# A change to a kernel

A Trainium2 kernel in raw Bass. Each change is traced through the code before it is run; then its result is given, and at the end why.

## The inputs

From the reference program:

~~~python
D_MODEL = 1024
BATCH = 1
SEQ = 1024
DEPTH = 1
N_MEM = 256
D_MIX = D_MODEL
RET_WIDTH = D_MIX // 2
RET_HEADS = 4
RET_HEAD_DIM = RET_WIDTH // RET_HEADS
POOL_WIDTH = D_MIX - RET_WIDTH
POOL_WINDOWS = (2, 4, 8, 16)
POOL_GROUP = POOL_WIDTH // len(POOL_WINDOWS)
IN_COLS = 4 * RET_WIDTH + POOL_WIDTH
CHUNK = 128
ROPE_BASE = 10000.0
XA_HEADS = 4
XA_HEAD_DIM = D_MODEL // XA_HEADS
D_FF = ((8 * D_MODEL // 3 + 255) // 256) * 256
CONV_WIDTH = 3
EPS = 1e-6
DEPTH_2 = 2
N_A_LAYERS = DEPTH_2 // 2
N_B_LAYERS = DEPTH_2 - N_A_LAYERS
HEAD_DIM = 128
GDN_HEADS = D_MODEL // HEAD_DIM
GDN_DK = HEAD_DIM
GDN_DV = HEAD_DIM
GDN_WIDTH = GDN_HEADS * HEAD_DIM
CONV_K = 4
CHUNK_2 = 64
FOX_HEADS = D_MODEL // HEAD_DIM
FOX_WIDTH = FOX_HEADS * HEAD_DIM
Q_BLOCK = 128
_drawn_inputs = setup_inputs
def setup_inputs(seed=0):
    out = dict(first_inputs(seed))
    for name, value in second_inputs(seed + 1).items():
        if name != "x":
            out[name + "_2"] = value
    return out
def setup_inputs(seed=0):
    import zlib
    import numpy as np
    out = dict(_drawn_inputs(seed))
    spreads = {}
    factors = {'ret_gn_g': 5.262,
     'xa_norm_g': 8.0,
     'mem_norm_g': 8.0,
     'ffn_norm_g': 3.037,
     'ffn_conv_b': 6.038,
     'kv_k_norm_2': 3.038,
     'fox_q_norm_2': 4.098}
    for name, (base, spread) in spreads.items():
        noise = np.random.default_rng([zlib.crc32(name.encode()), seed]).standard_normal(out[name].shape)
        drawn = base * np.exp(spread * noise) if base else spread * noise
        out[name] = __import__('jax').numpy.asarray(drawn.astype(out[name].dtype))
    for name, factor in factors.items():
        out[name] = (out[name] * factor).astype(out[name].dtype)
    return out
~~~

## The kernel

This version passes the check below. Parts that the changes do not touch are left out, as marked.

~~~python
import math
from contextlib import ExitStack
import numpy as np
import concourse.bass as bass
from concourse import mybir
F32 = mybir.dt.float32
F32R = mybir.dt.float32r
I32 = mybir.dt.int32
ALU = mybir.AluOpType
ACT = mybir.ActivationFunctionType
AX_X = mybir.AxisListType.X
P = 128
S = 1024
D = 1024
KT = D // P
HALF = 512
# ... lines 17 to 19 left out
RET_HEADS, RET_DH = 4, 128
XA_HEADS, XA_DH = 4, 256
POOL_WINDOWS = (16, 8, 4, 2)
PAD = 16
# ... lines 24 to 29 left out
LEVELS = (16, 32, 64)
BLK = 16
MASKED = 1e30
T_RET = 0
T_WOUT = T_RET + 4 * RET_HEADS + len(POOL_WINDOWS)
MIX_OUT = [("x", 0), ("x", 1), ("x", 2)]
# ... lines 36 to 38 left out
T_XQ = T_WOUT + len(MIX_OUT)
T_XO = T_XQ + KT
T_FF = T_XO + KT
T_GDN = T_FF + 2 * PAIRS + 2 * FF_STEPS
T_GO = T_GDN + 4 * GDN_HEADS
T_FOX = T_GO + KT
# ... lines 45 to 47 left out
    turn = [n_a] + list(range(n_a)) + list(range(n_a + 1, KT))
# ... lines 49 to 57 left out
    at = {slab: i for i, slab in enumerate(order + [(m, KT - 1) for m in FINAL])}
# ... lines 59 to 72 left out
EV_RET, EV_MEM = 0, T_WOUT
EV_XQ = EV_MEM + 2 * KT
# ... lines 75 to 122 left out
def build(nc, w_stream, x_t, mem_t, positions, vecs, rows, small_w, pool_w, consts, x_spill, c_rows, out):
    ctx = ExitStack()
    with ctx:
        def sb(name, shape, dt=F32):
            return ctx.enter_context(nc.sbuf_tensor(name, shape, dt))
        def sem(name):
            return ctx.enter_context(nc.semaphore(name))
        raw = [sb(f"w_raw{i}", [P, KT, P]) for i in range(2)]
        whi = [sb(f"w_hi{i}", [P, KT, P], F32R) for i in range(2)]
        wlo = [sb(f"w_lo{i}", [P, KT, P], F32R) for i in range(2)]
# ... lines 133 to 148 left out
        hhi = sb("h_hi", [P, KT, S], F32R)
        hlo = sb("h_lo", [P, KT, S], F32R)
        xres = sb("xres", [P, KT, S])
# ... lines 152 to 159 left out
        with nc.sbuf_tensor("yt", [P, KT, S], F32) as yt:
            pass
        with nc.sbuf_tensor("memx", [P, KT, N_MEM], F32) as memx, \
                nc.sbuf_tensor("mem_hi", [P, KT, N_MEM], F32R) as mem_hi, \
                nc.sbuf_tensor("mem_lo", [P, KT, N_MEM], F32R) as mem_lo, \
                nc.sbuf_tensor("w_hi2", [P, KT, P], F32R) as w_hi2, nc.sbuf_tensor("w_lo2", [P, KT, P], F32R) as w_lo2:
# ... lines 166 to 172 stand in the diff
                nc.sbuf_tensor("act_lo", [P, 4, S], F32R) as act_lo:
            pass
        X = xres[:, :, :].rearrange("p k s -> p (k s)")
# ... lines 176 to 180 left out
        AT, MT, TI, TT, V_RAW = [X[:, G0 + i * S:G0 + (i + 1) * S] for i in range(5)]
        XB = X[:, G0 + 5 * S:G0 + 5 * S + HALF]
        K_NORM, Q_NORM, R_K, R_Q, BETA_RK, BETA_RK2, DECAY_RK = range(7)
# ... lines 184 to 186 left out
        B_MT, B_TT, B_PROD = blocks[:, 0:SQ_PAD], blocks[:, SQ_PAD:2 * SQ_PAD], blocks[:, 2 * SQ_PAD:]
# ... lines 188 to 205 left out
        W_POOL = PAD + S
# ... lines 207 to 209 left out
        gp = [ctx.enter_context(nc.psum_tensor(f"gemm{i}", [P, S], F32)) for i in range(2)]
        ps = [ctx.enter_context(nc.psum_tensor(f"small{i}", [P, S], F32)) for i in range(2)]
        pa, pb = ps[0][:, :], ps[1][:, :]
# ... lines 213 to 215 left out
        def vc(name, i):
            return vec[:, VEC_AT[name] + i:VEC_AT[name] + i + 1]
# ... lines 218 to 229 left out
        w_gained, w_hi_done, w_split = sem("w_gained"), sem("w_hi_done"), sem("w_split")
        small_step, small_split = sem("small_step"), sem("small_split")
        eps_set = sem("eps_set")
        pe_slot = sem("pe_slot")
        tile_out, tile_added = sem("tile_out"), sem("tile_added")
# ... lines 235 to 239 left out
        h_hi_done, h_lo_done = sem("h_hi_done"), sem("h_lo_done")
        h_free = sem("h_free")
# ... lines 242 to 258 left out
        gd_conv, gd_silu, gd_ktok, gd_root = sem("gd_conv"), sem("gd_silu"), sem("gd_ktok"), sem("gd_root")
# ... lines 260 to 267 left out
        gd_kdec, v_turned, gd_vb = sem("gd_kdec"), sem("v_turned"), sem("gd_vb")
        gd_cols, y_summed, gd_o = sem("gd_cols"), sem("y_summed"), sem("gd_o")
        inv_turn, inv_tt = sem("inv_turn"), sem("inv_tt")
# ... lines 271 to 279 left out
        fx_rstd, fx_wide, fx_recip = sem("fx_rstd"), sem("fx_wide"), sem("fx_recip")
# ... lines 281 to 287 stand in the diff
        Y_GDN, Y_FOX = RET, RET + GDN
        PLANES_ZERO = 32
        F_MM, F_OUT, F_E, F_READY = 2, 2, 2, 1
# ... lines 291 to 296 stand in the diff
        SUM_PE = 4
        SQ_FIN, SQ_FOX, SQ_FP = KT * NFIN, KT * NFOX, KT * (NFP + 1)
# ... lines 299 to 311 stand in the diff
            return s + RISE.get(w, 0) % 3
# ... lines 313 to 345 left out
        def _(sp):
# ... lines 347 to 403 left out
            for n, runs in enumerate(FO_PIECES):
                t = T_FO + n
                sp.wait_ge(w_split, t - 1)
# ... lines 407 to 409 left out
            for k in range(KT):
                sp.wait_ge(tile_added, 3 * KT + k + 1)
                sp.dma_start(out[k][:, half(0)], xres[:, k, half(0)]).then_inc(stored, 16)
        @block.gpsimd
        def _(pool):
            nc.gpsimd.memset(unit_col[:, :], 1.0).then_inc(eps_set, 1)
# ... lines 416 to 426 stand in the diff
            split_slot(0, 0, 1)
            split_slot(1, 1, 1)
# ... lines 429 to 441 left out
            for c, width in ((0, N_AB), (N_AB, FOX)):
                nc.gpsimd.tensor_tensor(small_hl[:, :, 2 * c + width:2 * (c + width)], small_raw[:, :, c:c + width],
                                        small_hl[:, :, 2 * c:2 * c + width].bitcast(F32), ALU.subtract).then_inc(small_split, 1)
            def split_pair(i):
                for s in range(2):
                    pool.wait_ge(pe_slot, 2 * i + s - 1)
                    split_slot(2 * i + s, s, i + 1)
            split_slot(2, 0, 2, W_LAUNCH)
            pool.wait_ge(pe_slot, 2)
# ... lines 451 to 457 stand in the diff
                elif i == 2:
# ... lines 459 to 466 stand in the diff
                gain = vec[:, VEC_AT[name]:VEC_AT[name] + KT].rearrange("p (k a) -> p k a", a=1)
                pool.wait_ge(w_loaded[s], 32 * i + 16 * (t // 2 + 1))
                nc.gpsimd.tensor_tensor(raw[s][:, :, :], raw[s][:, :, :], gain.broadcast_to([P, KT, P]),
                                        ALU.mult).then_inc(w_gained, 1)
                pool.wait_ge(w_gained, 4 * i + (j + 1))
                pool.wait_ge(pe_slot, 4 * i + (t - 1))
                nc.gpsimd.tensor_tensor(whi[s][:, :, :], raw[s][:, :, :], unit, ALU.mult).then_inc(w_hi_done, 1)
                pool.wait_ge(w_hi_done, 4 * i + (t + 1))
                nc.gpsimd.tensor_tensor(wlo[s][:, :, :], raw[s][:, :, :], whi[s][:, :, :].bitcast(F32),
                                        ALU.subtract).then_inc(w_split, 1)
# ... lines 477 to 496 left out
        def _(pe):
            mm = nc.tensor.matmul
            def dot3(dst, w_hi, w_lo, a_hi, a_lo, first, last):
                mm(dst, w_hi, a_hi, start=first, stop=False)
                mm(dst, w_hi, a_lo, start=False, stop=False)
                return mm(dst, w_lo, a_hi, start=False, stop=last)
            def gemm_tile(t, b, a_hi, a_lo, width, fresh=None, among=None, s0=0, held=None, frees=False):
                d = b if held is None else held
                pe.wait_ge(w_split, t + 1)
                for k in range(KT):
                    if fresh is not None:
                        pe.wait_ge(h_lo_done, KT * fresh + k + 1)
                    for c in range(0, width, HALF):
                        w = min(HALF, width)
                        last = dot3(gp[b][:, c:c + w], whi[d][:, k, :], wlo[d][:, k, :],
                                    a_hi[:, k, c:c + w], a_lo[:, k, c:c + w], k == 0, k == KT - 1)
                        if k == KT - 1 and c + w == width:
                            last.then_inc(pe_slot, 1)
                        elif frees and c + w == width:
# ... lines 516 to 542 stand in the diff
            def last_groups(t0, prod, m, n_k=KT - 1):
                for k in range(n_k, KT):
                    pe.wait_ge(h_lo_done, KT * prod + k + 1)
                    for c in range(0, S, HALF):
                        last = dot3(gp[m][:, c:c + HALF], whi[m][:, k, :], wlo[m][:, k, :], hhi[:, k, c:c + HALF],
                                    hlo[:, k, c:c + HALF], False, k == KT - 1)
                last.then_inc(pe_slot, 1)
# ... lines 550 to 641 left out
            def turn8(dst, src, done):
                for n in range(NB):
                    last = nc.tensor.transpose(ck(dst, n), ck(src, n), ident)
                last.then_inc(done, 1)
            def ret_head(g, s):
                q, k = yt[:, g, :], H[:, g % 2, :]
                if s == 0:
                    pe.wait_ge(roped, 2 * g + 2)
                    if g:
                        pe.wait_ge(y_done, g)
                    turn8(pa, k, ret_turned)
                    pe.wait_ge(tile_out, 4 * g + 3)
                    turn8(pb, V_FEAT, ret_turned)
                if s == 3:
                    pe.wait_ge(ret_kz, g + 1)
                    for n in range(NB):
                        last = mm(ck(pa, n), ck(k, n), ck(q, n), start=True, stop=True)
                    last.then_inc(ret_scores, 1)
                if s == 5:
                    pe.wait_ge(ret_v, g + 1)
                    for n in range(NB - 1):
                        last = mm(ck(pb, n), ck(K_TOK, n), ck(V_TOK, n), start=True, stop=True)
                    last.then_inc(ret_kv, 1)
                if s == 12:
                    pe.wait_ge(ret_probs, g + 1)
                    pe.wait_ge(ret_states, g + 1)
                    for n in range(NB):
                        last = mm(ck(pa, n), ck(P_TOK, n), ck(V_TOK, n), start=True, stop=(n == 0))
                        if n:
                            last = mm(ck(pa, n), ck(N[:, 0, :], n), ck(STATES, n), start=False, stop=True)
                    last.then_inc(ret_out, 1)
                if s == (24 if g < RET - 1 else 22):
                    pe.wait_ge(y_scaled, g + 1)
                    turn8(pb, N[:, 1, :], y_wide)
# ... lines 676 to 682 left out
            def ret_among(w):
                def at(s):
# ... lines 685 to 687 left out
                        token_sums(pa[:, 0:NB], N[:, 2, :]).then_inc(norm_mm, 1)
# ... lines 689 to 698 stand in the diff
            for w in range(RET + 1):
                among = ret_among(w)
                if w == 0:
                    gemm_pair(T_RET, hhi, hlo, HMIX, among)
# ... lines 703 to 706 left out
            def pool_last(s):
                if s == 19:
                    pool_product(3)
            pe.wait_ge(tile_out, T_WOUT - 1)
            for i, (kind, m) in enumerate(MIX_OUT):
                t = T_WOUT + i
                if i >= 2:
                    kind_out, m_out = MIX_OUT[i - 2]
                    if kind_out == "x":
                        pe.wait_ge(tile_added, m_out + 1)
# ... lines 717 to 723 stand in the diff
                    gemm_tile(t, t % 2, hhi, hlo, S, held=MIX_HELD[i])
                else:
                    gemm_tile(t, t % 2, mem_hi, mem_lo, N_MEM, HMEM if m == 0 else None, held=MIX_HELD[i])
# ... lines 727 to 778 left out
            for w in range(XA_HEADS + 1):
                among = xa_among(w)
                if w < XA_HEADS:
# ... lines 782 to 794 stand in the diff
                    pe.wait_ge(tile_added, KT + m - 1)
# ... lines 796 to 802 stand in the diff
                    gemm_tile(6 * i + (T_FF - 2 + q), q % 2, hhi, hlo, S)
            def down_at(i, b, t0):
                for a in range(2):
                    t = t0 + a
                    pe.wait_ge(w_split, t + 1)
                    for q in range(4):
# ... lines 809 to 813 left out
                        for k in range(2):
                            for c in range(2):
                                last = dot3(ps[m % 2][:, c * HALF:(c + 1) * HALF], whi[a][:, 2 * q + k, :], wlo[a][:, 2 * q + k, :],
# ... lines 817 to 823 stand in the diff
                    token_sums(pa[:, 0:NB], N[:, 2, :]).then_inc(norm_mm, 1)
# ... lines 825 to 834 stand in the diff
            up_at(2)
            down_at(1, 1, T_FF + 14)
            with pe.Fori(1, FF_STEPS // 2) as r:
# ... lines 838 to 888 left out
            NL = len(LEVELS)
# ... lines 890 to 905 left out
            def gdn_front(h, s):
# ... lines 907 to 928 left out
                if s == at + 4:
                    pe.wait_ge(gd_silu, 3 * h + 2)
# ... lines 931 to 936 left out
                if s == at + 8:
# ... lines 938 to 954 stand in the diff
                            if l < NL - 1:
                                last = mm(pa[:, n * 64:n * 64 + 64], ck(MT, n), even(ck(TI, n), b), start=True, stop=True)
                            else:
# ... lines 958 to 964 stand in the diff
                        else:
                            pe.wait_ge(tt_in, 16 * (g + 1))
                        for n in range(NB):
# ... lines 968 to 981 stand in the diff
                        else:
                            pe.wait_ge(gd_attn, g + 1)
# ... lines 984 to 991 stand in the diff
# ... lines 992 to 1014 left out
            for w in range(GDN + 1):
                among = gdn_among(w)
# ... lines 1017 to 1142 left out
        def _(act):
# ... lines 1144 to 1251 left out
            for w in range(RET + 1):
                g, h = w - 1, w
                for s in range(65):
# ... lines 1255 to 1267 left out
                    if w == RET and s in POOL_AT:
                        pool_scaled(POOL_AT.index(s))
                    if w == RET and s in (50, 52, 54, 56):
# ... lines 1271 to 1276 stand in the diff
                            act.wait_ge(ret_kv, g)
                        A(K_TOK, pa, ACT.Copy, scale=cn("zeta", g, 1)).then_inc(ret_kz, 1)
                    if s == 12:
# ... lines 1280 to 1283 left out
                        if w == RET:
                            for k in range(5):
                                act.dma_start(xres[:, k, :], x_t[k]).then_inc(x_loaded[k], 16)
# ... lines 1287 to 1310 left out
            for i, (kind, m) in enumerate(MIX_OUT):
                if kind == "x":
                    act.wait_ge(tile_added, m + 1)
                    square(NXA, m, xres[:, m, :])
                else:
                    if i > w_last:
                        act.wait_ge(pe_slot, T_WOUT + w_last + 1)
                        for k in range(2 * (i - w_last - 1), 2 * (i - w_last)):
                            hi_gained(k)
                    dst = Nf[:, m * N_MEM:(m + 1) * N_MEM] if m < KT else \
# ... lines 1321 to 1327 stand in the diff
            for w in range(XA_HEADS + 1):
                g, h = w - 1, w
                for s in range(33):
                    if h < XA_HEADS and s in (16, 32):
# ... lines 1332 to 1336 left out
                    if w == 0 and s == 18:
# ... lines 1338 to 1345 stand in the diff
                    u = 2 * g + f
# ... lines 1347 to 1364 left out
            for k in range(KT - 2, KT):
# ... lines 1366 to 1374 stand in the diff
                square(NFF, m, xres[:, m, :])
            act.wait_ge(norm_mm, NFF + 1)
# ... lines 1377 to 1379 left out
            def up(i, b):
                for j in range(2):
                    act.wait_ge(ff_conv, 4 * i + (2 * j + 1))
                    A(H[:, 2 * j, :], H[:, 2 * j, :], ACT.Silu).then_inc(ff_gate, 1)
                    if j == 0 and not (isinstance(i, int) and i < 2):
                        act.wait_ge(pe_slot, 6 * i + (T_FF - 2))
# ... lines 1386 to 1437 left out
            NL = len(LEVELS)
# ... lines 1439 to 1450 left out
            def hi_y(k):
                if k < KT - 1:
                    act.wait_ge(h_free, FREE_GO + k + 1)
                else:
                    act.wait_ge(pe_slot, T_GO)
                act.wait_ge(y_done, Y_GDN + k + 1)
                A(hhi[:, k, :], yt[:, k, :], ACT.Copy).then_inc(h_hi_done, 1)
# ... lines 1458 to 1493 left out
            def head_root(h, i):
                act.wait_ge(gd_ss, 3 * h + (2 if i == K_NORM else 3))
# ... lines 1496 to 1504 stand in the diff
                        last = A(ck(N[:, 2, :], n), ck(N[:, 3, :], n), ACT.Copy, scale=by_head[:, g % 2, DECAY_RK, n:n + 1])
# ... lines 1506 to 1522 stand in the diff
                at = chain_at(w)
# ... lines 1524 to 1593 left out
            def hi_y(k):
                act.wait_ge(h_free, FREE_FO + k + 1)
                act.wait_ge(fx_y, 2 * k + 2)
                A(hhi[:, k, :], yt[:, k, :], ACT.Copy).then_inc(h_hi_done, 1)
# ... lines 1598 to 1706 left out
        def _(dve):
# ... lines 1708 to 1714 left out
            def add_square(j, k):
                n = KT * j + k
                wide = j != NMEM
                ssq = H[:, 0, :] if j == NXA else N[:, 2, :] if wide else H[:, 1, 0:N_MEM]
                src = squares(j, k)
                dve.wait_ge(sq_ready, n + 1)
                if k == 0:
                    if j:
                        dve.wait_ge(norm_mm, j)
                    V.tensor_copy(ssq, src).then_inc(sq_added, 1)
                else:
                    dve.wait_ge(sq_added, n)
                    V.tensor_tensor(ssq, ssq, src, ALU.add).then_inc(sq_added, 1)
# ... lines 1728 to 1732 left out
            def lo_part(p, k, src, dst_hi, dst_lo):
                dve.wait_ge(h_hi_done, KT * p + k + 1)
                V.tensor_tensor(dst_lo[:, k, :], src, dst_hi[:, k, :].bitcast(F32), ALU.subtract).then_inc(h_lo_done, 1)
# ... lines 1736 to 1802 left out
            def ret_head(g, s):
                if s == 0:
                    dve.wait_ge(ret_turned, 2 * g + 2)
                    if g:
                        dve.wait_ge(ret_out, g)
                    V.tensor_tensor(chunks(V_TOK), chunks(pb), by_token(chunks(pb), R_H), ALU.mult).then_inc(ret_v, 1)
                if s == 3:
                    dve.wait_ge(ret_scores, g + 1)
                    settle()
                    V.tensor_tensor(chunks(P_TOK), chunks(pa), over(cn("dmat", g), NB), ALU.mult).then_inc(ret_probs, 1)
                if s == 5:
                    dve.wait_ge(ret_kv, g + 1)
                    for n in range(NB - 1):
                        if n == 0:
                            done(V.tensor_copy(ck(STATES, 1), ck(pb, 0)))
                        else:
                            settle()
                            last = V.scalar_tensor_tensor(ck(STATES, n + 1), ck(STATES, n), RET_DECAY[g], ck(pb, n), ALU.mult, ALU.add)
                            if n < NB - 2:
                                done(last)
                    last.then_inc(ret_states, 1)
                if s == 14:
                    dve.wait_ge(y_squared, g + 1)
                    V.tensor_reduce(R_O, chunks(N[:, 1, :]), AX_X, ALU.add).then_inc(y_summed, 1)
                if s == 16:
                    dve.wait_ge(y_root, g + 1)
                    V.reciprocal(R_O, R_O).then_inc(y_rstd, 1)
                if s == (26 if g < RET - 1 else 20):
                    dve.wait_ge(y_wide, g + 1)
# ... lines 1832 to 1844 stand in the diff
                    settle()
                    src, dst = dst, (POOL_C if dst is POOL_B else POOL_B)
                    step *= 2
                if j:
                    dve.wait_ge(pool_mm, j)
                else:
                    dve.wait_ge(y_wide, RET)
                done(V.scalar_tensor_tensor(POOLED[:, PAD:], src[:, 2 * PAD:], 1.0 / win, POOL_U[:, 2 * PAD:], ALU.mult, ALU.subtract))
                done(V.tensor_tensor(POOLED[:, 0:PAD], src[:, PAD:2 * PAD], cn("pool_rcnt", j, PAD), ALU.mult))
                settle()
                V.tensor_tensor(POOLED[:, 0:PAD], POOLED[:, 0:PAD], POOL_U[:, PAD:2 * PAD], ALU.subtract).then_inc(pool_in, 1)
            for w in range(RET + 1):
# ... lines 1857 to 1863 stand in the diff
                        t = T_RET + 4 * h + 3
                        dve.wait_ge(pe_slot, t + 1)
# ... lines 1866 to 1868 left out
                        V.tensor_tensor(H[:, 2 + h % 2, :], gp[t % 2][:, :], WIDE_MIX, ALU.mult).then_inc(tile_out, 1)
                    if w == RET and s == 13:
                        dve.wait_ge(ret_out, RET)
                        dve.wait_ge(roped, 2 * RET)
                        V.memset(POOL_U[:, 0:PAD], 0.0)
# ... lines 1874 to 1879 stand in the diff
                                lo_part(HRET, k, yt[:, k, :], hhi, hlo)
                        pool(s // 16 - 1, POOL_WINDOWS[s // 16 - 1])
            for k in range(4, KT):
                lo_part(HRET, k, yt[:, k, :], hhi, hlo)
            for k in range(KT):
                add_square(NMEM, k)
            def add_x(i, m):
# ... lines 1887 to 1892 stand in the diff
            dve.wait_ge(h_lo_done, KT * (HMEM + 1))
# ... lines 1894 to 1901 stand in the diff
                                       ALU.subtract).then_inc(h_lo_done, 1)
            add_square(NXA, KT - 1)
# ... lines 1904 to 1907 left out
# ... lines 1908 to 1915 stand in the diff
# ... lines 1916 to 1920 left out
                    if w and s % 16 == 3:
# ... lines 1922 to 1926 left out
# ... lines 1927 to 1944 stand in the diff
            dve.wait_ge(sq_added, KT * (NFF + 1))
            V.memset(Nf[:, 0:2], 0.0)
            V.memset(Nf[:, FP:FP + 2], 0.0).then_inc(pads_zero, 1)
            def conv(i, j, v, cols, t_down=None):
# ... lines 1949 to 1952 left out
                if isinstance(i, int) and i == 0:
                    dve.wait_ge(pe_slot, T_FF + q + 1)
# ... lines 1955 to 2126 left out
            def block_inverses(h):
# ... lines 2128 to 2148 left out
                for b in (4, 8):
                    n, cube, shape = BLK // (2 * b), b * b * b, [N_BLK, b, b, b]
                    part = B_W[:, 0:n * b * b].rearrange("p (a i j) -> p a i j", i=b, j=b)
                    for left, right, dst in ((sub(B_MT, b, 0, b), sub(B_TT, b, b, b), part),
# ... lines 2153 to 2159 left out
                        for a in range(n):
                            prod = B_PROD[:, a * cube:(a + 1) * cube].rearrange("p (i j k) -> p i j k", j=b, k=b)
# ... lines 2162 to 2183 left out
            def gdn_front(h, s):
# ... lines 2185 to 2223 left out
                if s == at + 10:
                    block_inverses(h)
                    dve.wait_ge(gd_sq, 3 * h + 3)
                    token_totals(by_head[:, h % 2, Q_NORM, :], pa).then_inc(gd_ss, 1)
            def gdn_back(g, w, s):
                if s in (1, 3, 5):
                    tap(g, 2, (5 - s) // 2)
# ... lines 2231 to 2237 stand in the diff
                            V.tensor_copy(XB[64:P, :], pa[64:P, 0:HALF]).then_inc(inv_x, 1)
                            continue
# ... lines 2240 to 2252 stand in the diff
                if s >= at and (s - at) // 3 < NB:
# ... lines 2254 to 2585 left out
~~~

## The check

Each version is built for the chip and then run in the instruction-level simulator with its race detector on. The run must end, and the outputs must be finite and agree with the reference within bounds. A version can fail by a data race, a semaphore race, a deadlock, NaN or inf, wrong values, a read of memory that it has not written, or a refusal by the build. The simulator fills memory that was never written with NaN and refuses most reads of bytes that still belong to an earlier tile.

## Change 1, to the kernel above

~~~diff
--- before.py
+++ after.py
@@ -166,7 +166,7 @@
             pass
         whi.append(w_hi2)
         wlo.append(w_lo2)
-        W_LAUNCH, W_MIXED = len(whi), len(whi) + 1
+        W_MEM, W_LAUNCH, W_MIXED = len(whi) - 1, len(whi), len(whi) + 1
         whi.extend([w_hi3, w_hi4])
         wlo.extend([w_lo3, w_lo4])
         with nc.sbuf_tensor("act_hi", [P, 4, S], F32R) as act_hi, \
@@ -281,7 +281,7 @@
         out_ready = sem("out_ready")
         RET, GDN, FOX = RET_HEADS, GDN_HEADS, FOX_HEADS
         NMIX, NMEM, NXA, NFF, NFIN, NGDN, NGP, NFOX, NFP = range(9)
-        FREE_GO, FREE_FO = KT - 1, 2 * (KT - 1)
+        FREE_XO, FREE_FF, FREE_GO, FREE_FO = [i * (KT - 1) for i in range(1, 5)]
         S_MIX, S_FF, S_GDN, S_GP, S_FOX, S_FP = range(6)
         W_MIX, W_FF, W_GDN, W_FIN, W_GP, W_FOX, W_FP = range(7)
         HMIX, HRET, HMEM, HXA, HXO, HFF, HGDN, HGO, HFOX, HFO = range(10)
@@ -291,6 +291,7 @@
         C_MM, C_MOVED = 2, 16
         MIX_HELD = [0, W_MIXED] + [i % 3 for i in range(2, len(MIX_OUT))]
         XO_EARLY = 2 * 2 * (KT - 2)
+        XO_SPLITS = [(XA_HEADS - 1, 20), (XA_HEADS - 1, 22), (XA_HEADS - 1, 24), (XA_HEADS - 1, 26), (XA_HEADS, 0), (XA_HEADS, 1)]
         N_GROUPS = 2 * KT * (KT - 1)
         OUT_POOL = 5
         POOL_AT = (36, 46, 60)
@@ -299,13 +300,17 @@
         ACC = {0: H[:, 2, :], 1: H[:, 3, :]}
         FO_FROM, FO_TO = 4, 67
         GO_FROM, GO_TO = 1, 62
+        RET_LAG = {1: 7}
+        def xo_groups(s):
+            return 2 + (XO_EARLY - 2) * s // 31 if s >= 0 else 0
         def go_groups(w, s):
             return N_GROUPS * min(max(s - GO_FROM, 0), GO_TO - GO_FROM) // (GO_TO - GO_FROM) if w == GDN else 0
         RISE = {1: 3, 2: 2, 3: 1}
+        LEVEL_SLOTS = 3
         def level_at(w):
-            return 6 + RISE.get(w, 0)
+            return 9 + RISE.get(w, 0)
         def chain_at(w):
-            return level_at(w) + 4 * len(LEVELS)
+            return level_at(w) + LEVEL_SLOTS * len(LEVELS)
         def front_at(w):
             return chain_at(w) + 3 * NB if w else 45
         def beside(w, s):
@@ -416,11 +421,15 @@
             nc.gpsimd.memset(eps[:, :], EPS).then_inc(eps_set, 1)
             pool.dma_start(vec[:, :], vecs).then_inc(vec_loaded, 16)
             unit = unit_col[:, 0:1].rearrange("p (a b) -> p a b", a=1).broadcast_to([P, KT, P])
-            def split_slot(t, s, turn, into=None):
-                d = s if into is None else into
+            def hi_slot(t, s, turn, d):
                 pool.wait_ge(w_loaded[s], 16 * turn)
                 nc.gpsimd.tensor_tensor(whi[d][:, :, :], raw[s][:, :, :], unit, ALU.mult).then_inc(w_hi_done, 1)
+            def split_slot(t, s, turn, into=None, behind=False):
+                d = s if into is None else into
+                hi_slot(t, s, turn, d)
                 pool.wait_ge(w_hi_done, t + 1)
+                if behind:
+                    pool.wait_ge(w_split, t)
                 nc.gpsimd.tensor_tensor(wlo[d][:, :, :], raw[s][:, :, :], whi[d][:, :, :].bitcast(F32),
                                         ALU.subtract).then_inc(w_split, 1)
             pool.wait_ge(eps_set, 2)
@@ -451,7 +460,7 @@
             split_slot(3, 1, 2)
             with pool.Fori(2, T_WOUT // 2) as i:
                 split_pair(i)
-            for i in range(len(MIX_OUT)):
+            for i, (kind, m) in enumerate(MIX_OUT):
                 t = T_WOUT + i
                 if i == 1:
                     pool.wait_ge(y_done, RET)
@@ -459,8 +468,18 @@
                     pool.wait_ge(h_lo_done, KT * (HRET + 1))
                 else:
                     pool.wait_ge(pe_slot, t - 1 if i < 1 else t - 2)
-                split_slot(t, t % 2, t // 2 + 1, MIX_HELD[i])
-            with pool.Fori(T_XQ // 2, T_FOX // 2) as i:
+                if kind == "x":
+                    split_slot(t, t % 2, t // 2 + 1, MIX_HELD[i], i > 0)
+                else:
+                    hi_slot(t, t % 2, t // 2 + 1, MIX_HELD[i])
+            pool.wait_ge(w_split, T_XQ)
+            with pool.Fori(T_XQ // 2, T_FF // 2 + 1) as i:
+                split_pair(i)
+            pool.wait_ge(h_lo_done, KT * (HXO + 1))
+            split_slot(T_FF + 2, 0, T_FF // 2 + 2, W_MEM)
+            pool.wait_ge(pe_slot, T_FF + 2)
+            split_slot(T_FF + 3, 1, T_FF // 2 + 2)
+            with pool.Fori(T_FF // 2 + 2, T_FOX // 2) as i:
                 split_pair(i)
             def fox_slot(i, j):
                 t, s, name = T_FOX + j, j % 2, ("kv_g", "fox_g", "kv_g", "fox_g")[j]
@@ -516,27 +535,29 @@
                             last.then_inc(h_free, 1)
                         if among is not None:
                             among(s0 + 2 * k + c // HALF)
-            def gemm_pair(t, a_hi, a_lo, fresh, among=None, held=(0, 1), second_out=None):
-                for k in range(KT):
+            def gemm_pair(t, a_hi, a_lo, fresh, among=None, held=(0, 1), second=None):
+                n = 0
+                for k, b in [(k, b) for k in range(KT - 2) for b in range(2)] + [(k, b) for b in range(2) for k in (KT - 2, KT - 1)]:
                     pe.wait_ge(h_lo_done, KT * fresh + k + 1)
-                    for b in range(2):
-                        if k == 0:
-                            pe.wait_ge(w_split, t + b + 1)
-                            if b and second_out is not None:
-                                pe.wait_ge(tile_out, second_out)
-                        for c in range(2):
-                            at = slice(c * HALF, (c + 1) * HALF)
-                            d = held[b]
-                            last = dot3(gp[b][:, at], whi[d][:, k, :], wlo[d][:, k, :], a_hi[:, k, at], a_lo[:, k, at],
-                                        k == 0, k == KT - 1)
-                            if k == KT - 1 and c:
-                                last.then_inc(pe_slot, 1)
-                            if among is not None:
-                                among(4 * k + 2 * b + c)
-            def early_group(t0, prod, i, n_k=KT - 1):
+                    if k == 0:
+                        pe.wait_ge(w_split, t + b + 1)
+                        if b and second is not None:
+                            pe.wait_ge(*second)
+                    for c in range(2):
+                        at = slice(c * HALF, (c + 1) * HALF)
+                        d = held[b]
+                        last = dot3(gp[b][:, at], whi[d][:, k, :], wlo[d][:, k, :], a_hi[:, k, at], a_lo[:, k, at],
+                                    k == 0, k == KT - 1)
+                        if k == KT - 1 and c:
+                            last.then_inc(pe_slot, 1)
+                        if among is not None:
+                            among(n)
+                        n += 1
+            def early_group(t0, prod, i, n_k, out):
                 m, k, c = i // (2 * n_k), i % (2 * n_k) // 2, i % 2 * HALF
                 if k == c == 0:
                     pe.wait_ge(w_split, t0 + m + 1)
+                    pe.wait_ge(tile_out, out + m)
                 pe.wait_ge(h_lo_done, KT * prod + k + 1)
                 dot3(gp[m][:, c:c + HALF], whi[m][:, k, :], wlo[m][:, k, :], hhi[:, k, c:c + HALF], hlo[:, k, c:c + HALF],
                      k == 0, False)
@@ -689,10 +710,10 @@
                     if w == 0 and s == 46:
                         pe.wait_ge(norm_rstd, S_MIX + 1)
                         spread(pa, R_H).then_inc(norm_wide, 1)
-                    if w == 1 and s == 0:
+                    if w == 1 and s == RET_LAG[1]:
                         pe.wait_ge(wide_out, 1)
                     if w:
-                        ret_head(w - 1, s)
+                        ret_head(w - 1, s - RET_LAG.get(w, 0))
                     if w == RET and s in POOL_AT:
                         pool_product(POOL_AT.index(s))
                 return at
@@ -717,7 +738,7 @@
                     else:
                         pe.wait_ge(tile_out, EV_MEM + m_out + 1)
                 if i == 0:
-                    gemm_pair(T_WOUT, hhi, hlo, HRET, pool_last, MIX_HELD[0:2], T_WOUT)
+                    gemm_pair(T_WOUT, hhi, hlo, HRET, pool_last, MIX_HELD[0:2], (tile_out, T_WOUT))
                 elif i == 1:
                     continue
                 elif kind == "x":
@@ -782,13 +803,12 @@
                     for j in range(2):
                         t = T_XQ + 2 * w + j
                         pe.wait_ge(tile_out, EV_XQ + 2 * w + j - 1)
-                        gemm_tile(t, t % 2, hhi, hlo, S, HXA if w == j == 0 else None, among, 16 * j)
+                        gemm_tile(t, t % 2, hhi, hlo, S, HXA if w == j == 0 else None, among, 16 * j, frees=t == T_XO - 1)
                 else:
-                    pe.wait_ge(tile_out, EV_XQ + KT)
                     for s in range(32):
+                        for i in range(xo_groups(s - 1), xo_groups(s)):
+                            early_group(T_XO, HXO, i, KT - 2, EV_XQ + KT - 1)
                         among(s)
-                        if s < XO_EARLY:
-                            early_group(T_XO, HXO, s, KT - 2)
             for m in range(KT):
                 t = T_XO + m
                 if m >= 2:
@@ -796,7 +816,7 @@
                 if m < 2:
                     last_groups(T_XO, HXO, m, KT - 2)
                 else:
-                    gemm_tile(t, t % 2, hhi, hlo, S)
+                    gemm_tile(t, t % 2, hhi, hlo, S, frees=t == T_FF - 1)
             def up_at(i):
                 for q in range(4):
                     pe.wait_ge(tile_out, 4 * i + (EV_FF + q - 1))
@@ -817,7 +837,7 @@
                                             act_hi[:, 2 * b + k, c * HALF:(c + 1) * HALF],
                                             act_lo[:, 2 * b + k, c * HALF:(c + 1) * HALF], k == 0, k == 1)
                         last.then_inc(pe_slot if q == 3 else down_mm, 1)
-            pe.wait_ge(tile_added, 2 * KT)
+            pe.wait_ge(tile_added, 2 * KT - 1)
             def ff_start(s):
                 if s == 25:
                     pe.wait_ge(sq_added, KT * (NFF + 1))
@@ -825,10 +845,10 @@
                 if s == 28:
                     pe.wait_ge(norm_rstd, S_FF + 1)
                     spread(pa, R_H).then_inc(norm_wide, 1)
-            gemm_pair(T_FF, hhi, hlo, HFF, ff_start)
+            gemm_pair(T_FF, hhi, hlo, HFF, ff_start, second=(tile_added, 2 * KT))
             for q in range(2, 4):
                 pe.wait_ge(tile_out, EV_FF + q - 1)
-                gemm_tile(T_FF + q, q % 2, hhi, hlo, S)
+                gemm_tile(T_FF + q, q % 2, hhi, hlo, S, held=W_MEM if q == 2 else None)
             pe.wait_ge(wide_out, 2)
             up_at(1)
             down_at(0, 0, T_FF + 8)
@@ -938,17 +958,12 @@
                     pe.wait_ge(gd_mt, h + 1)
                     turn8(pa, q, gd_turned)
             def gdn_back(g, w, s):
-                if s == level_at(w) + 10:
-                    pe.wait_ge(gd_silu, 3 * g + 3)
-                    pe.wait_ge(inv_tt, NL * g + NL - 1)
-                    turn8(pb, V_RAW, v_turned)
                 for l, b in enumerate(LEVELS):
-                    at = level_at(w) + 4 * l
+                    at = level_at(w) + LEVEL_SLOTS * l
                     if s == at:
                         if l:
                             pe.wait_ge(inv_t, (NL - 1) * g + l)
                         else:
-                            pe.wait_ge(gd_kdec, g + 1)
                             pe.wait_ge(gd_ss, 3 * g + 3)
                             pe.wait_ge(ti_in, 16 * (g + 1))
                         for n in range(NB):
@@ -958,7 +973,7 @@
                                 last = mm(pa[64:P, n * 64:n * 64 + 64], ck(MT, n)[0:64, 64:P], ck(TI, n)[0:64, 0:64],
                                           start=True, stop=True)
                         last.then_inc(inv_x_mm, 1)
-                    if s == at + 2 and l < NL - 1:
+                    if s == at + 1 and l < NL - 1:
                         pe.wait_ge(inv_x, NL * g + l + 1)
                         if l:
                             pe.wait_ge(inv_tt, NL * g + l)
@@ -968,14 +983,14 @@
                             last = mm(pa[:, HALF + n * 64:HALF + n * 64 + 64], ck(TT, n), XB[:, n * 64:n * 64 + 64],
                                       start=True, stop=True)
                         last.then_inc(inv_y_mm, 1)
-                    if s == at + 2 and l == NL - 1:
+                    if s == at + 1 and l == NL - 1:
                         pe.wait_ge(inv_x, NL * g + l + 1)
                         pe.wait_ge(inv_tt, NL * g + l)
                         for n in range(NB):
                             last = mm(pa[0:64, HALF + n * 64:HALF + n * 64 + 64], XB[64:P, n * 64:n * 64 + 64],
                                       ck(TT, n)[64:P, 64:P], start=True, stop=True)
                         last.then_inc(inv_y_mm, 1)
-                    if s == at + 4 and l < NL - 1:
+                    if s == at + LEVEL_SLOTS and l < NL - 1:
                         pe.wait_ge(inv_t, (NL - 1) * g + l + 1)
                         if l:
                             pe.wait_ge(inv_tt, NL * g + l)
@@ -984,8 +999,13 @@
                             if g:
                                 pe.wait_ge(y_done, Y_GDN + g)
                         turn8(pb, TI, inv_turn)
+                if s == level_at(w) + LEVEL_SLOTS * (NL - 1) + 1:
+                    pe.wait_ge(gd_silu, 3 * g + 3)
+                    pe.wait_ge(inv_tt, NL * g + NL - 1)
+                    turn8(pb, V_RAW, v_turned)
                 at = chain_at(w)
                 if s == at + 1:
+                    pe.wait_ge(gd_kdec, g + 1)
                     pe.wait_ge(inv_tt, NL * (g + 1))
                     pe.wait_ge(gd_qg, g + 1)
                     pe.wait_ge(gd_vb, g + 1)
@@ -1271,6 +1291,7 @@
                         hi_mixed((s - 50) // 2)
                     if g < 0:
                         continue
+                    s -= RET_LAG.get(w, 0)
                     if s == 0:
                         act.wait_ge(ret_turned, 2 * g + 1)
                         if g:
@@ -1321,7 +1342,9 @@
                         H[:, 2:4, :].rearrange("p a (k m) -> p (a k) m", m=N_MEM)[:, m - KT, :]
                     evac(T_WOUT + i, 0, dst, (T_WOUT + i) % 2, ACT.Copy, N_MEM)
             def hi_y(k):
-                if k == 0:
+                if k < KT - 1:
+                    act.wait_ge(h_free, FREE_XO + k + 1)
+                else:
                     act.wait_ge(pe_slot, T_XO)
                 act.wait_ge(xa_y, 2 * (k // 2) + 2)
                 A(hhi[:, k, :], yt[:, k, :], ACT.Copy).then_inc(h_hi_done, 1)
@@ -1338,8 +1361,8 @@
                         for b in range(2):
                             act.wait_ge(mem_turned, b + 1)
                             A(N[:, 2 + b, :], ps[b][:, :], ACT.Copy).then_inc(mem_v, 1)
-                    if w == XA_HEADS and s < KT - 2:
-                        hi_y(s)
+                    if (w, s) in XO_SPLITS:
+                        hi_y(XO_SPLITS.index((w, s)))
                     if g < 0 or s == 32:
                         continue
                     f = s // 16
@@ -1366,9 +1389,10 @@
                 hi_y(k)
             for m in range(KT):
                 if m == KT - 1:
-                    act.wait_ge(pe_slot, T_FF)
                     for k in range(KT):
-                        if k == KT - 1:
+                        if k < KT - 1:
+                            act.wait_ge(h_free, FREE_FF + k + 1)
+                        else:
                             act.wait_ge(tile_added, 2 * KT)
                         A(hhi[:, k, :], xres[:, k, :], ACT.Copy, scale=vc("ffn_g", k)).then_inc(h_hi_done, 1)
                 act.wait_ge(tile_added, KT + m + 1)
@@ -1496,9 +1520,9 @@
                 ss = by_head[:, h % 2, i, :]
                 A(ss, ss, ACT.Sqrt, bias=eps[:, 0:1]).then_inc(gd_root, 1)
             def gdn_back(g, w, s):
+                if s == 2:
+                    head_root(g, Q_NORM)
                 if s == 0:
-                    head_root(g, Q_NORM)
-                if s == 1:
                     act.wait_ge(gd_ktok, 2 * g + 2)
                     act.wait_ge(gd_cols, 2 * g + 1)
                     for n in range(NB):
@@ -1506,17 +1530,17 @@
                     last.then_inc(gd_kdec, 1)
                 if s == 6:
                     gdn_silu(g, 2)
-                if s == level_at(w) + 10:
+                if s == level_at(w) + LEVEL_SLOTS * (NL - 1) + 1:
                     act.wait_ge(v_turned, g + 1)
                     for n in range(NB):
                         last = A(ck(N[:, 3, :], n), ck(pb, n), ACT.Copy, scale=by_head[:, g % 2, K_NORM, n:n + 1])
                     last.then_inc(gd_vb, 1)
                 for l in range(NL):
-                    if s == level_at(w) + 4 * l + 4 and l < NL - 1:
+                    if s == level_at(w) + LEVEL_SLOTS * (l + 1) and l < NL - 1:
                         act.wait_ge(inv_turn, (NL - 1) * g + l + 1)
                         act.wait_ge(inv_y_mm, NL * g + l + 1)
                         A(TT, pb, ACT.Copy).then_inc(inv_tt, 1)
-                    if s == level_at(w) + 4 * l + 2 and l == NL - 1:
+                    if s == level_at(w) + LEVEL_SLOTS * l + 1 and l == NL - 1:
                         act.wait_ge(inv_y_mm, NL * (g + 1))
                         A(chunks(TT)[0:64, :, 64:P], pa[0:64, HALF:S].rearrange("p (n c) -> p n c", c=64),
                           ACT.Copy).then_inc(inv_tt, 1)
@@ -1832,13 +1856,15 @@
                     dve.wait_ge(z_gate, g + 1)
                     V.scalar_tensor_tensor(yt[:, g, :], pb, vc("gn_g", g), H[:, 2 + g % 2, :], ALU.mult,
                                            ALU.mult).then_inc(y_done, 1)
-            def pool(j, win):
-                t, W = T_RET + 4 * RET + j, W_POOL
+            def pool_tile(j):
+                t = T_RET + 4 * RET + j
                 dve.wait_ge(pe_slot, t + 1)
                 if j:
                     dve.wait_ge(pool_in, j)
                 V.tensor_tensor(POOL_U[:, PAD:], gp[t % 2][:, :], WIDE_MIX, ALU.mult).then_inc(tile_out, 1)
-                dve.wait_ge(tile_out, t + 1)
+            def pool(j, win):
+                W = W_POOL
+                dve.wait_ge(tile_out, T_RET + 4 * RET + j + 1)
                 src, dst, step = POOL_U, POOL_B, 1
                 while step < win:
                     done(V.tensor_tensor(dst[:, PAD:], src[:, PAD:], src[:, PAD - step:W - step], ALU.add))
@@ -1857,7 +1883,7 @@
                 g, h = w - 1, w
                 for s in range(69):
                     if g >= 0:
-                        ret_head(g, s)
+                        ret_head(g, s - RET_LAG.get(w, 0))
                     if h < RET and s in (24, 40):
                         rope(h, s // 40)
                     if h < RET and s == 64:
@@ -1874,6 +1900,8 @@
                         V.memset(POOL_B[:, 0:PAD], 0.0)
                         V.memset(POOL_C[:, 0:PAD], 0.0).then_inc(pads_zero, 1)
                         dve.wait_ge(pads_zero, 1)
+                    if w == RET and s in (18, 36, 52, 68):
+                        pool_tile((18, 36, 52, 68).index(s))
                     if w == RET and s in (20, 36, 52, 68):
                         if s == 68:
                             for k in range(RET):
@@ -1887,6 +1915,11 @@
                 dve.wait_ge(pe_slot, T_WOUT + i + 1)
                 dve.wait_ge(x_loaded[m], 32)
                 V.tensor_tensor(xres[:, m, :], gp[(T_WOUT + i) % 2][:, :], xres[:, m, :], ALU.add).then_inc(tile_added, 1)
+            def mem_low(i):
+                t = T_WOUT + i
+                dve.wait_ge(w_hi_done, t + 1)
+                V.tensor_tensor(wlo[MIX_HELD[i]][:, :, :], raw[t % 2][:, :, :], whi[MIX_HELD[i]][:, :, :].bitcast(F32),
+                                ALU.subtract).then_inc(w_split, 1)
             for m in range(2):
                 add_x(m, m)
             norm_to_h(NMEM, HMEM, KT, lambda k: memx[:, k, :], "mem_g", mem_hi, mem_lo)
@@ -1894,8 +1927,13 @@
             add_square(NXA, 0)
             for i, (kind, m) in enumerate(MIX_OUT):
                 if kind == "x" and m >= 2:
+                    if MIX_OUT[i + 1][0] == "m":
+                        mem_low(i + 1)
+                        mem_low(i + 2)
                     add_x(i, m)
                     add_square(NXA, m - 1)
+                elif kind == "m" and i >= 2 and MIX_OUT[i - 1][0] == MIX_OUT[i - 2][0] == "m":
+                    mem_low(i)
             for k in range(KT):
                 dve.wait_ge(h_hi_done, KT * HXA + k + 1)
                 V.scalar_tensor_tensor(hlo[:, k, :], xres[:, k, :], vc("xa_g", k), hhi[:, k, :].bitcast(F32), ALU.mult,
@@ -1908,8 +1946,9 @@
             settle()
             for w in range(XA_HEADS + 1):
                 for s in range(32):
-                    if w == XA_HEADS and 1 <= s < KT - 1:
-                        lo_part(HXO, s - 1, yt[:, s - 1, :], hhi, hlo)
+                    if (w, s) in XO_SPLITS:
+                        k = XO_SPLITS.index((w, s))
+                        lo_part(HXO, k, yt[:, k, :], hhi, hlo)
                     f = s // 16
                     u = 2 * (w - 1) + f
                     if w and s % 16 == 0:
@@ -1927,18 +1966,22 @@
                         V.tensor_tensor(p3, p3, r3, ALU.mult).then_inc(xa_probs, 1)
             for k in range(KT - 2, KT):
                 lo_part(HXO, k, yt[:, k, :], hhi, hlo)
+            def lo_ffn(k):
+                dve.wait_ge(h_hi_done, KT * HFF + k + 1)
+                V.scalar_tensor_tensor(hlo[:, k, :], xres[:, k, :], vc("ffn_g", k), hhi[:, k, :].bitcast(F32), ALU.mult,
+                                       ALU.subtract).then_inc(h_lo_done, 1)
             for m in range(KT):
+                if m == KT - 1:
+                    for k in range(5):
+                        lo_ffn(k)
                 dve.wait_ge(pe_slot, T_XO + m + 1)
                 V.tensor_tensor(xres[:, m, :], gp[m % 2][:, :], xres[:, m, :], ALU.add).then_inc(tile_added, 1)
                 if 0 < m < KT - 1:
                     add_square(NFF, m - 1)
             dve.wait_ge(tile_added, 2 * KT)
-            for k in range(KT):
-                if k == KT - 1:
-                    add_square(NFF, KT - 2)
-                dve.wait_ge(h_hi_done, KT * HFF + k + 1)
-                V.scalar_tensor_tensor(hlo[:, k, :], xres[:, k, :], vc("ffn_g", k), hhi[:, k, :].bitcast(F32), ALU.mult,
-                                       ALU.subtract).then_inc(h_lo_done, 1)
+            for k in range(5, KT):
+                lo_ffn(k)
+            add_square(NFF, KT - 2)
             add_square(NFF, KT - 1)
             dve.wait_ge(norm_root, NFF + 1)
             V.reciprocal(R_H, R_H).then_inc(norm_rstd, 1)
@@ -2231,7 +2274,7 @@
                 if s == 4:
                     query_cols(g)
                 for l, b in enumerate(LEVELS):
-                    at = level_at(w) + 4 * l
+                    at = level_at(w) + LEVEL_SLOTS * l
                     if s == at:
                         dve.wait_ge(inv_x_mm, NL * g + l + 1)
                         if l == NL - 1:
@@ -2240,13 +2283,13 @@
                         mask = cn("levels", l, P // 2).rearrange("p (a c) -> p a c", a=1).broadcast_to([P, NB, P // 2])
                         V.tensor_tensor(XB.rearrange("p (n c) -> p n c", c=P // 2),
                                         pa[:, 0:HALF].rearrange("p (n c) -> p n c", c=P // 2), mask, ALU.mult).then_inc(inv_x, 1)
-                    if s == at + 2 and l < NL - 1:
+                    if s == at + 1 and l < NL - 1:
                         dve.wait_ge(inv_y_mm, NL * g + l + 1)
                         if l:
                             dve.wait_ge(inv_turn, (NL - 1) * g + l)
                         V.tensor_tensor(even(TI, b), even(TI, b), pa[:, HALF:S].rearrange("p (a b) -> p a b", b=b),
                                         ALU.add).then_inc(inv_t, 1)
-                if s == level_at(w) + (9 if w == 1 else 7):
+                if s == level_at(w) + (6 if w == 1 else 4):
                     dve.wait_ge(gd_growth, g + 1)
                     V.tensor_tensor(N[:, 1, :], N[:, 1, :], yt[:, g, :], ALU.mult).then_inc(gd_qg, 1)
                 at = chain_at(w)
~~~

### Trace

1. The hunks in order.
   - Names: `W_MEM` = 2, `FREE_XO/FF/GO/FO` = 7/14/21/28, `XO_SPLITS`, `RET_LAG`, `xo_groups`, and `LEVEL_SLOTS` = 3 with level base 9.
   - Pool: `hi_slot` split off; `behind` wait on `w_split`; mem tiles get only the hi part; `T_FF+2` goes to `whi[2]/wlo[2]`.
   - PE: `gemm_pair` order; `early_group` waits on `tile_out`; retention lag; `h_free` on tiles `T_XO-1` and `T_FF-1`; spread early groups; split `tile_added` wait; level steps, with the V transpose and `gd_kdec` wait moved.
   - ACT: lag; `h_free` waits; hi parts earlier; `kdec` at 0, Q root at 2.
   - DVE: `pool_tile`, `mem_low`, XO lo parts, `lo_ffn`, level slots.

2. Does `w_split` with two producers become ambiguous? For a mem tile t, DVE waits `w_hi_done >= t+1`. Pool issues that hi part after the lo part of any earlier x tile, and the Trainium skill's PSUM page calls GpSimdE's queue strict FIFO. Its GPSIMD page warns that Q7 cores may run apart, though an instruction completes only when all eight finish. For x tile t after mem tiles, Pool runs `pool.wait_ge(w_split, t)`, so its increment follows DVE's. After the loop, `pool.wait_ge(w_split, T_XQ)` precedes the sole-producer loop. Each increment has one possible rank.

3. Can `mem_low` deadlock? At x index 3 (t=23), `mem_low(4)` and `mem_low(5)` come before `add_x(3)`. Hi of index 4 waits `pe_slot >= 22`, so only tiles 20 and 21 must be done, and `add_x(0), add_x(1)` already ran. Index 5's hi needs tile 22 done; PE needed tile 20 added, which DVE did in `add_x(0)`. The rest of `MIX_OUT` is left out, so two mem tiles after each such x is not visible; the `elif` takes further runs of mem tiles. Buffers: a mem tile's index i uses slot i%3, last read at i-3 or earlier; `pe_slot >= t-2` covers that, and DVE inherits it through `w_hi_done`. Raw reload follows `w_split`.

4. Is `whi[2]` free for tile 62? T_WOUT=20; with 24 mix tiles T_XQ=44, T_XO=52, T_FF=60. `memx, mem_hi, mem_lo` take 24 KiB and `w_hi2, w_lo2` 8 KiB, alongside `yt`'s 32 KiB: the pair would lie on `yt` planes 6 and 7. Pool waits `h_lo_done >= KT*(HXO+1)`, after the hi and lo reads of `yt`. Overlaid `act_lo` planes 2 and 3 belong to `b=1`, filled from up step 1, whose tiles follow 62 on PE. Turns: 62 and 63 both need turn 32, equal to `T_FF//2+2`. Tile 63 waits `pe_slot >= 62`; tile 64 reuses slot 0 with `pe_slot >= 63`.

5. `h_free`: a freeing tile adds 7, for k=0..6. Old `FREE_GO=7` implies one earlier freeing tile; its lines are left out, and the retention-to-mix handover, with `hi_mixed` at 50 to 56 under the last pool tile, fits. XO then waits 8..14, FF 15..21, GO 22..28. For XO, tile 51 frees k=0 after step 17 and ACT waits at 20; k=3 frees after step 23 and ACT waits at 26. The increment rides on the last matmul of both halves, so `hlo` reads are covered too. `xa_y` for k=3 is 4, heads 0 and 1; k=4,5 need 6, head 2, whose steps all have w=3. Its producing lines are left out, but nothing printed runs past that w.

6. Early groups: at s=0, i=0,1; at s=31 the total is 2+22=24=`XO_EARLY`. Groups 0..11 fill `gp[0]` after `EV_XQ+7`, 12..23 fill `gp[1]` after `EV_XQ+8`. Those counts are the drains of tiles 50 and 51. k=4 starts at i=8, about s=9, and DVE's lo part is at (4,0). No cycle.

7. FF start. ACT at m=7 has waited `tile_added >= KT+7`, so `xres` 0..6 is final. DVE does `lo_ffn(0..4)` before adding m=7; these need only `h_free` from tile 59, which itself waits `tile_added >= KT+6`, already reached. k=7 waits 2*KT, given by DVE's add. PE starts `gp[0]` at 2*KT-1, tile m=6 drained, and `gp[1]` at 2*KT. `add_square(NFF,6)` follows the lo parts; ACT squared 6 before its m=7 branch. No bank is written before its drain.

8. `gemm_pair`: k 0..5 for both b gives n=0..23; b=0 k=6,7 gives 24..27; b=1 gives 28..31. Each bank gets start at k=0 and stop at k=7 once. `pool_last` at 19 stays inside k=4, before k=7 needs `pool_mm` 4. `ff_start` at 25 waits for squares that need no later PE work.

9. Retention lag for w=1: PE, ACT and DVE all shift by 7. DVE steps become 7,10,12,21,23,33, keeping their order with ropes at 24 and 40; PE's last, 31, fits under 64. `wide_out` is waited at 7, before `turn8(pa)`. Some ACT drains now precede ret steps; their destinations are partly left out. `pool_tile(0)` at 18 writes `POOL_U` after the waits on `ret_out` and `roped` at 13. It now precedes `y_wide`, yet the printed code attaches that wait to `POOLED`. The exact placement of `POOL_U` is left out.

10. GDN levels: chain start is 9+9=18, formerly 6+12=18. At s=12 PE does `turn8(pb, TI)`, then level 1's product; at 13 it waits `inv_x` and `inv_tt`. V's transpose at 16 now follows the last y product, needing `inv_tt` 2 and `gd_silu` 3; ACT waits `v_turned`, then `inv_y_mm`. PE reaches both. Offsets 6 and 4 keep `gd_qg` at 18 and 13.

11. Does moving `gd_kdec` expose a read? `kdec` writes `N[:, 2]`, read in the chain, where the wait now stands. ACT's V write to `N[:, 3]` waits `v_turned`, and PE's V transpose waits `gd_silu` 3g+3, from ACT's Silu issued after `kdec`. `pa` stays covered by `gd_ss`, and `pb`'s first transpose by `gd_attn`. Q root at 2 precedes DVE's `query_cols` at 4. K columns for `kdec` at 0 appear to come from the front; nothing printed in the back before 4 produces them.

12. Riskiest is the shared `w_split` with DVE writing `wlo`; `pool.wait_ge(w_split, t)`, `pool.wait_ge(w_split, T_XQ)` and `w_hi_done` close it. Next are `h_free` offsets and `POOL_U`, resting partly on left-out lines. No printed line leads to a fault; the forecast is a pass.

Verdict before the run: it passes the check (chance of passing: 77 in 100).

### Result

The version passed the check. It also gave the right result on a Trainium2 chip.

## Why change 1 passed

A near version failed with a semaphore race:

~~~text
SemaphoreRace: Pool (I-585) increments semaphore 118:w_split from 44 to 45 and is not ordered after SP (I-19682)'s wait for it >= 44, which can be met by DVE (I-15921) (incremented it to 44) and also by this update: on hardware the wait may pass after either.
~~~

From that version to this one:

~~~diff
--- before.py
+++ after.py
@@ -473,4 +473,5 @@
                 else:
                     hi_slot(t, t % 2, t // 2 + 1, MIX_HELD[i])
+            pool.wait_ge(w_split, T_XQ)
             with pool.Fori(T_XQ // 2, T_FF // 2 + 1) as i:
                 split_pair(i)
@@ -535,5 +536,5 @@
                         if among is not None:
                             among(s0 + 2 * k + c // HALF)
-            def gemm_pair(t, a_hi, a_lo, fresh, among=None, held=(0, 1), second_out=None):
+            def gemm_pair(t, a_hi, a_lo, fresh, among=None, held=(0, 1), second=None):
                 n = 0
                 for k, b in [(k, b) for k in range(KT - 2) for b in range(2)] + [(k, b) for b in range(2) for k in (KT - 2, KT - 1)]:
@@ -541,6 +542,6 @@
                     if k == 0:
                         pe.wait_ge(w_split, t + b + 1)
-                        if b and second_out is not None:
-                            pe.wait_ge(tile_out, second_out)
+                        if b and second is not None:
+                            pe.wait_ge(*second)
                     for c in range(2):
                         at = slice(c * HALF, (c + 1) * HALF)
@@ -738,5 +739,5 @@
                         pe.wait_ge(tile_out, EV_MEM + m_out + 1)
                 if i == 0:
-                    gemm_pair(T_WOUT, hhi, hlo, HRET, pool_last, MIX_HELD[0:2], T_WOUT)
+                    gemm_pair(T_WOUT, hhi, hlo, HRET, pool_last, MIX_HELD[0:2], (tile_out, T_WOUT))
                 elif i == 1:
                     continue
@@ -845,5 +846,5 @@
                     pe.wait_ge(norm_rstd, S_FF + 1)
                     spread(pa, R_H).then_inc(norm_wide, 1)
-            gemm_pair(T_FF, hhi, hlo, HFF, ff_start)
+            gemm_pair(T_FF, hhi, hlo, HFF, ff_start, second=(tile_added, 2 * KT))
             for q in range(2, 4):
                 pe.wait_ge(tile_out, EV_FF + q - 1)
~~~

`w_split` gains a second producer: `mem_low` on DVE increments it for the mem tiles, Pool for all others. T_WOUT is 20 and T_XQ is 44, so tile 43 ends the mix.

The near version's message shows DVE taking the count to 44 and Pool taking it from 44 to 45. Of the lines that differ, the one that touches `w_split` there is `pool.wait_ge(w_split, T_XQ)`; the `second` lines add a wait on `tile_added` before tile 61 writes `gp[1]`, which the message does not concern. Without it, `split_pair(22)` starts tile 44 behind `pool.wait_ge(pe_slot, 2 * i + s - 1)`, that is 43. This proves that tiles 0 to 42 are done and says nothing about DVE's low part of tile 43. Pool's increment could land first and satisfy SP's wait for 44.

That SP wait probably guards the reload of `raw[1]`; its lines are left out. The printed FO loop has the pattern `sp.wait_ge(w_split, t - 1)`, which for tile 45 gives 44. A reload could then overwrite weights that DVE still reads. That damage was not run.

With the line, the 45th increment, Pool's, follows the 44th, DVE's. Inside the mix, `behind` does the same for x tiles with `pool.wait_ge(w_split, t)`, and `dve.wait_ge(w_hi_done, t + 1)` puts DVE behind Pool's earlier work.

The deciding rule comes from the message and the repair: an increment that could also meet a wait must be ordered after that wait or, as here, after the other producer's increment that meets it.

The trace in hindsight. The forecast was right. Step 2 decided it: it names both guards, including the wait for T_XQ, though it does not work out that `pe_slot >= 43` alone would leave tile 43 open.

Step 5 is false in "frees k=0 after step 17": the freeing matmul is issued before `among(17)`, and the one for k=3 before `among(23)`. Step 6 is false in "about s=9": `xo_groups(9)` is 8, so i=8 is issued at s=10. Neither changes the outcome.

Steps 3, 5, 9 and 11 rested on left-out lines: the rest of `MIX_OUT`, the earlier freeing tile, `POOL_U` and the K columns. The check found no fault in them on its run, and the chip's result was right.

To carry over. When part of a semaphore's increments moves to another engine, check each handover between producers, the last one before a loop included: the next producer's increment must come after the waits that it could also meet, or after the other's final increment, as the waits on `w_split` and on `w_hi_done` put it here, since a wait on consumer progress may trail it by a tile.
